# A change to a kernel

A Trainium2 kernel in Tile. Each change is traced through the code before it is run; then its result is given, and at the end why.

## The inputs

From the reference program:

~~~python
D_MODEL = 1024
BATCH = 1
SEQ = 2048
DEPTH = 1
N_MIXERS = 3
HEAD_DIM = 64
N_HEADS = D_MODEL // HEAD_DIM
REL_BUCKETS = 32
REL_MAX_DIST = 2048
Q_BLOCK = 128
LN_EPS = 1e-5
GLA_HEADS = 4
GLA_DK = D_MODEL // 2 // GLA_HEADS
GLA_DV = D_MODEL // GLA_HEADS
GLA_GATE_RANK = 16
GLA_TAU = 16.0
GLA_CHUNK = 64
GLA_IN = 2 * GLA_HEADS * GLA_DK + 2 * GLA_HEADS * GLA_DV + GLA_GATE_RANK
NSA_KV_GROUPS = 4
NSA_Q_PER_KV = N_HEADS // NSA_KV_GROUPS
CMP_LEN = 32
CMP_STRIDE = 16
CMP_HIDDEN = 256
SEL_LEN = 64
SEL_TOP = 16
WIN_LEN = 512
NSA_IN = N_HEADS * HEAD_DIM + 6 * NSA_KV_GROUPS * HEAD_DIM + 3 * N_HEADS
DIL_GROUPS = ((128, 1), (512, 4), (2048, 16))
DIL_IN = len(DIL_GROUPS) * 3 * N_HEADS * HEAD_DIM
D_FF = 2816
CONV_W = 3
DN_ALPHA = (2 * DEPTH) ** 0.25
DN_BETA = (8 * DEPTH) ** -0.25
kernel_name = "hybrid_gla_nsa_dilated_deepnorm"
_drawn_inputs = setup_inputs
def setup_inputs(seed: int = 0) -> dict:
    key = jax.random.key(seed)
    keys = iter(jax.random.split(key, 32))
    def nrm(shape, std):
        return std * jax.random.normal(next(keys), shape, jnp.float32)
    n_a, n_b, n_c = (len(range(m, DEPTH, N_MIXERS)) for m in range(N_MIXERS))
    D = D_MODEL
    hd = N_HEADS * HEAD_DIM
    return {
        'x': nrm((BATCH, SEQ, D), 1.0),
        'c': nrm((BATCH, D), 1.0),
        'rel_table': nrm((REL_BUCKETS, N_HEADS), 0.5),
        'mod_w': nrm((DEPTH, 2, D, 3 * D), 0.5 * D ** -0.5),
        'mod_b': nrm((DEPTH, 2, 3 * D), 0.02),
        'ln_g': 1.0 + nrm((DEPTH, 2, D), 0.02),
        'ln_b': nrm((DEPTH, 2, D), 0.02),
        'gla_w_in': nrm((n_a, D, GLA_IN), D ** -0.5),
        'gla_w_a2': nrm((n_a, GLA_GATE_RANK, GLA_HEADS * GLA_DK), GLA_GATE_RANK ** -0.5),
        'gla_b_a': nrm((n_a, GLA_HEADS * GLA_DK), 0.1),
        'gla_norm_g': 1.0 + nrm((n_a, GLA_DV), 0.02),
        'gla_w_o': nrm((n_a, GLA_HEADS * GLA_DV, D), DN_BETA * (GLA_HEADS * GLA_DV) ** -0.5),
        'nsa_w_in': nrm((n_b, D, NSA_IN), D ** -0.5),
        'nsa_cmp_pe': nrm((n_b, 2, CMP_LEN, HEAD_DIM), 0.1),
        'nsa_cmp_w1': nrm((n_b, 2, CMP_LEN * HEAD_DIM, CMP_HIDDEN), (CMP_LEN * HEAD_DIM) ** -0.5),
        'nsa_cmp_b1': nrm((n_b, 2, CMP_HIDDEN), 0.02),
        'nsa_cmp_w2': nrm((n_b, 2, CMP_HIDDEN, HEAD_DIM), CMP_HIDDEN ** -0.5),
        'nsa_w_o': nrm((n_b, hd, D), DN_BETA * hd ** -0.5),
        'dil_w_in': nrm((n_c, D, DIL_IN), D ** -0.5),
        'dil_w_o': nrm((n_c, hd, D), DN_BETA * hd ** -0.5),
        'ffn_w_up': nrm((DEPTH, D, 2 * D_FF), D ** -0.5),
        'ffn_conv_w': nrm((DEPTH, CONV_W, D_FF), CONV_W ** -0.5),
        'ffn_conv_b': nrm((DEPTH, D_FF), 0.02),
        'ffn_w_down': nrm((DEPTH, D_FF, D), DN_BETA * D_FF ** -0.5),
    }
def setup_inputs(seed=0):
    import zlib
    import numpy as np
    out = dict(_drawn_inputs(seed))
    spreads = {}
    factors = {'gla_b_a': 3.161, 'gla_norm_g': 21.464, 'ffn_conv_b': 8.0}
    for name, (base, spread) in spreads.items():
        noise = np.random.default_rng([zlib.crc32(name.encode()), seed]).standard_normal(out[name].shape)
        drawn = base * np.exp(spread * noise) if base else spread * noise
        out[name] = __import__('jax').numpy.asarray(drawn.astype(out[name].dtype))
    for name, factor in factors.items():
        out[name] = (out[name] * factor).astype(out[name].dtype)
    return out
~~~

## The kernel

This version passes the check below. Parts that the changes do not touch are left out, as marked.

~~~python
from contextlib import ExitStack
import concourse.bass as bass
import concourse.tile as tile
from concourse import mybir
from concourse.masks import make_identity
from concourse._compat import with_exitstack
F32 = mybir.dt.float32
F32R = mybir.dt.float32r
U32 = mybir.dt.uint32
AF = mybir.ActivationFunctionType
ALU = mybir.AluOpType
PSUM = bass.MemoryType.PSUM
DRAM = bass.MemoryType.DRAM
P = 128
D = 1024
S = 2048
KT = D // P
NH = 4
DV = 256
TB = 512
NTB = S // TB
CH = 64
DFF = 2816
NJ = DFF // P
HALF = 1024
NP = NJ // 2
AHEAD = 2
SPIN = (20, 6, 9)
KEEP = [2] * 10 + [1] * 4 + [0] * 10 + [1] * 8
ALPHA = 2.0 ** 0.25
EPS = 1e-5
QSCALE = 128 ** -0.5
@with_exitstack
def kernel_body(
    ctx: ExitStack,
    tc: tile.TileContext,
    x: bass.AP,
    xT: bass.AP,
    cT: bass.AP,
    mws: bass.AP,
    mwg: bass.AP,
    mbs: bass.AP,
    mbg: bass.AP,
    lncol: bass.AP,
    lnrow: bass.AP,
    wab: bass.AP,
    wa: bass.AP,
    wa2: bass.AP,
    ba: bass.AP,
    ng: bass.AP,
    wup: bass.AP,
    cw: bass.AP,
    cb: bass.AP,
    wdn: bass.AP,
    out: bass.AP,
):
    nc = tc.nc
    load = nc.sync.dma_start
    store = nc.sync.dma_start
    const = ctx.enter_context(tc.tile_pool(name="const", bufs=1))
    smp = ctx.enter_context(tc.tile_pool(name="smp", bufs=6))
    rawp = ctx.enter_context(tc.tile_pool(name="rawp", bufs=4))
    hlp = ctx.enter_context(tc.tile_pool(name="hlp", bufs=4))
    t2p = ctx.enter_context(tc.tile_pool(name="t2p", bufs=5))
    zp = ctx.enter_context(tc.tile_pool(name="zp", bufs=4))
    ps = ctx.enter_context(tc.tile_pool(name="ps", bufs=1, space=PSUM))
    dram = ctx.enter_context(tc.tile_pool(name="dram", bufs=1, space=DRAM))
    def order(later, earlier):
        tc.add_manual_dep(later.ins, earlier.ins.name,
                          mybir.DependencyInfo(mybir.DependencyClass.NoSync, mybir.DependencyReason.DATA),
                          reason="issue order")
    def load_later(dst, src):
        order(load(dst, src), stream_loads[-1])
    def psum(tag, bufs=1):
        return ps.tile([P, 512], F32, tag=tag, name="ps_" + tag, bufs=bufs)
    def raw_tile(name="raw"):
        return rawp.tile([P, 1024], F32, tag="raw", name=name)
    def z_tile(name="z"):
        return zp.tile([P, 1024], F32, tag="z", name=name)
    turn = [0]
    def hl_tile(tag=None):
        if tag is None:
            tag = ("h0", "h1", "h2", "h2")[turn[0] % 4]
            turn[0] += 1
        return hlp.tile([P, 2, 1024], F32R, tag=tag, name="hl", bufs=2 if tag == "h2" else 1)
    def act_tile(name):
        return actp.tile([P, 2, 512], F32R, tag="act", name=name)
    def split(h, l, src, lsrc=None):
        if "last" in accs:
            order(nc.scalar.copy(h, src), accs["last"])
        else:
            nc.scalar.copy(h, src)
        return nc.vector.tensor_tensor(l, src if lsrc is None else lsrc, h.bitcast(F32), op=ALU.subtract)
    def mm3(po, a, b, first, last, resumed=False):
        nc.tensor.matmul(po, a[0], b[0], start=first, stop=False, skip_group_check=resumed)
        nc.tensor.matmul(po, a[0], b[1], start=False, stop=False, skip_group_check=resumed)
        return nc.tensor.matmul(po, a[1], b[0], start=False, stop=last, skip_group_check=resumed)
    stream = []
    issued = []
    stream_loads = []
    taken = [0]
    ahead = [0]
    loaded = []
    accs = {}
    def load_unit():
        raw = raw_tile()
        stream_loads.append(load(raw, stream[len(stream_loads)][0]))
        loaded.append(raw)
    def issue(n):
        while len(issued) < min(n, len(stream)):
            src, fold, keep_in, kept = stream[len(issued)]
            if kept is not None:
                hl = hl_tile()
                stream_loads.append(load(hl.bitcast(F32), kept))
                issued.append(hl)
                continue
            if not loaded:
                load_unit()
            raw = loaded.pop(0)
            if fold is not None:
                fold(raw)
            hl = hl_tile()
            split(hl[:, 0], hl[:, 1], raw)
            if keep_in is not None:
                store(keep_in, hl.bitcast(F32))
            issued.append(hl)
    def unit():
        n = taken[0]
        taken[0] += 1
        issue(n + 1 + ahead[0])
        return issued[n]
    c_sb = const.tile([P, KT], F32, name="c_sb")
    load(c_sb, cT)
    mbs_sb = const.tile([P, 2, KT, 2], F32, name="mbs_sb")
    load(mbs_sb, mbs)
    cs = const.tile([P, KT], F32, name="cs")
    nc.scalar.activation(cs, c_sb, AF.Silu)
    nc.vector.tensor_scalar(mbs_sb[:, :, :, 1], mbs_sb[:, :, :, 1], 1.0, None, op0=ALU.add)
    ones = const.tile([P, P], F32, name="ones")
    nc.vector.memset(ones, 1.0)
    one = ones[:, 0:1]
    still = const.tile([P, 256], F32R, name="still")
    nc.vector.memset(still.bitcast(F32), 1.0)
    mhalf = const.tile([P, 4], F32, name="mhalf")
    nc.vector.memset(mhalf, -0.5)
    def rsqrt_eps(o, i):
        nc.gpsimd.tensor_scalar(o, i, EPS, None, op0=ALU.add)
        nc.gpsimd.tensor_tensor(o, o, mhalf[:, 0:o.shape[1]], op=ALU.pow)
    ident = const.tile([P, P], F32, name="ident")
    make_identity(nc, ident)
    maskf = const.tile([P, P], F32, name="maskf")
    nc.gpsimd.memset(maskf, 1.0)
    nc.gpsimd.affine_select(out=maskf, in_=maskf, pattern=[[1, P]], compare_op=ALU.is_ge, fill=0.0,
                            base=0, channel_multiplier=-1)
    mask = maskf.bitcast(U32)
    md = const.tile([P, 2, KT, 2], F32, name="md")
    lnc = const.tile([P, 2, KT], F32, name="lnc")
    ba_sb = const.tile([P, NH], F32, name="ba_sb")
    ng_sb = const.tile([P, 2], F32, name="ng_sb")
    cw_sb = const.tile([P, NJ, 3], F32, name="cw_sb")
    cb_sb = const.tile([P, NJ], F32, name="cb_sb")
    halo = const.tile([P, NJ, 2], F32, name="halo")
    A2 = const.tile([P, KT], F32, name="A2")
    B2 = const.tile([P, KT], F32, name="B2")
    zn_d = [dram.tile([P, D], F32, name=f"zn_d{i}") for i in range(S // P)]
    hc_d = [[dram.tile([P, NP, 512], F32, name=f"hc_d{h}_{i}") for i in range(7)] for h in range(2)]
    wc_d = [dram.tile([P, NP, 512], F32, name=f"wc_d{i}") for i in range(7)]
    wh_d = [dram.tile([P, 2, 1024], F32, name=f"wh_d{j}") for j in range(NJ)]
    ws_d = [dram.tile([P, 2, 512], F32, name=f"ws_d{j}") for j in range(NJ)]
    xt_d = [[[dram.tile([P, 1024], F32, name=f"xt_d{h}_{i}_{r}") for r in range(2)] for i in range(7)] for h in range(2)]
    wq_d = [dram.tile([P, 2, 1024], F32, name=f"wq_d{n}") for n in range(32)]
    xm2_d = [[dram.tile([P, 2, TB], F32, name=f"xm2_d{t}_{k}") for k in range(4)] for t in range(NTB)]
    G2_d = dram.tile([P, D], F32, name="G2_d")
    def mod_cols(s, pr, qs, raws=None, after=None, rows=range(KT)):
        if raws is None:
            raws = {}
            for q in qs:
                raws[q] = raw_tile("mraw")
                load(raws[q], mws[s, pr, q])
        for dk in rows:
            if dk // 2 not in qs:
                continue
            wk = raws[dk // 2][:, dk % 2 * 512:dk % 2 * 512 + 512]
            sc = cs[:, dk:dk + 1]
            if dk == 0:
                accs[s, pr] = t2p.tile([P, 512], F32, tag="t2", name="macc")
                i = nc.vector.tensor_scalar(accs[s, pr], wk, sc, None, op0=ALU.mult)
                if after is not None:
                    order(i, after)
            else:
                acc = accs[s, pr]
                accs["last"] = nc.vector.scalar_tensor_tensor(acc, wk, sc, acc, op0=ALU.mult, op1=ALU.add)
    def mod_rows_pe(pr, raws, rows, pm):
        for c in range(4):
            for dk in rows:
                wk = raws[dk // 2][:, dk % 2 * 512 + c * P:dk % 2 * 512 + c * P + P]
                mm = nc.tensor.matmul(pm[:, 4 + c:5 + c], wk, cs[:, dk:dk + 1], start=dk == rows[0], stop=dk == rows[-1])
        return mm
    def mod_fin(s, pr, pm=None):
        acc = accs.pop((s, pr))
        o = md[:, s, 2 * pr:2 * pr + 2]
        b = mbs_sb[:, s, 2 * pr:2 * pr + 2]
        if pm is None:
            pm = psum("w", 4)
        else:
            nc.vector.tensor_tensor(o, pm[:, 4:8].rearrange("p (k c) -> p k c", k=2), b, op=ALU.add)
            b = o
        for c in range(4):
            mm = nc.tensor.matmul(pm[:, c:c + 1], acc[:, c * P:c * P + P], one, start=True, stop=True)
        nc.vector.tensor_tensor(o, pm[:, 0:4].rearrange("p (k c) -> p k c", k=2), b, op=ALU.add)
        return mm
    def gate_step(s, dk, gs):
        if dk == 0:
            gs["acc"] = actp.tile([P, D], F32, tag="act", name="gacc")
        acc = gs["acc"]
        raw = raw_tile("graw")
        load(raw, mwg[s, dk])
        if dk == 0:
            nc.vector.tensor_scalar(acc, raw, cs[:, 0:1], None, op0=ALU.mult)
        else:
            nc.vector.scalar_tensor_tensor(acc, raw, cs[:, dk:dk + 1], acc, op0=ALU.mult, op1=ALU.add)
    def gate_end(s, G, gs):
        load(G, mbg[s:s + 1].partition_broadcast(P))
        for hf in range(2):
            pm = psum("w", 4)
            sl = slice(hf * 512, hf * 512 + 512)
            nc.tensor.matmul(pm, ones, gs["acc"][:, sl], start=True, stop=True)
            nc.vector.scalar_tensor_tensor(G[:, sl], pm, 1.0, G[:, sl], op0=ALU.add, op1=ALU.add)
    X_AT = ((0, 0), (1, 0), (1, 1), (0, 1))
    def x_raw(hf, n, pr, r):
        half, b = X_AT[n]
        load(r, xm2_d[2 * hf + b][2 * half + pr].rearrange("p k t -> p (k t)"))
    def x_pre(hf, pr):
        b11, b21, b22, b12 = [z_tile("xp") for _ in range(4)]
        for n, r in ((0, b11), (3, b12), (2, b22), (1, b21)):
            x_raw(hf, n, pr, r)
        sub = lambda o, a, b: nc.vector.tensor_tensor(o, a, b, op=ALU.subtract)
        sub(b11, b12, b11)
        store(xt_d[hf][4][pr], b11)
        sub(b12, b22, b12)
        store(xt_d[hf][6][pr], b12)
        sub(b22, b22, b11)
        store(xt_d[hf][5][pr], b22)
        sub(b21, b21, b22)
        store(xt_d[hf][3][pr], b21)
    PROD = (0, 1, 5, 6, 4, 3, 2)
    def u_tile(up, name="U"):
        return up.tile([P, 1032], F32, tag="U", name=name, bufs=2)
    def x_stage(up, hf, i):
        raws = []
        for pr in range(2):
            if hf == 0 and i in PROD[:4]:
                r = u_tile(up, "xs")[:, 0:1024]
            else:
                r = z_tile("xs")
            if i < 3:
                x_raw(hf, i, pr, r)
# ... lines 258 to 261 left out
    def x_tile(pool, i):
        tag = "xa" if i in PROD[:4] else "xb"
        return pool.tile([P, 2, 1024], F32R, tag=tag, name="xc", bufs=8 if tag == "xa" else 6)
    def x_fill(pool, X, i, raws, tiles=()):
        X[i] = []
        for pr in range(2):
            t = tiles[pr] if tiles else x_tile(pool, i)
            split(t[:, 0], t[:, 1], raws[pr])
            for k in range(2):
                X[i].append((t[:, 0, k * 512:k * 512 + 512], t[:, 1, k * 512:k * 512 + 512]))
    steps = {}
    pos = [0]
    def at_unit(u, fn, *a):
        steps.setdefault(u, []).append((fn, a))
    def tick():
        u = pos[0]
        pos[0] += 1
        for fn, a in steps.pop(u, []):
            fn(*a)
    pad = ctx.enter_context(tc.tile_pool(name="pad", bufs=1, side="right"))
    pad.tile([P, 56], F32, name="pad")
    gp = ctx.enter_context(tc.tile_pool(name="gp", bufs=1, side="right"))
    if True:
        abx, actx = ExitStack(), ExitStack()
        ab = abx.enter_context(tc.tile_pool(name="ab", bufs=1, reuse_waits="tile"))
        actp = actx.enter_context(tc.tile_pool(name="actp", bufs=16, side="right", reuse_waits="tile"))
        xrow = x.rearrange("(t p) d -> t p d", p=P)
        def make_xm(tb):
            xm = []
            for pr in range(4):
                raw = raw_tile("xraw")
                load(raw, xT[tb, pr])
                for k in range(2):
                    kt = 2 * pr + k
                    r = raw[:, k * 512:k * 512 + 512]
                    nc.vector.tensor_scalar(r, r, md[:, 0, kt, 1:2], md[:, 0, kt, 0:1], op0=ALU.mult, op1=ALU.add)
                    t = act_tile("xm")
                    split(t[:, 0], t[:, 1], r)
                    xm.append(t)
            return xm
        G1 = gp.tile([P, D], F32, tag="G", name="G1")
        def fold_G1(half):
            def f(raw):
                rv = raw.rearrange("p (k c) -> p k c", k=2)
                g = G1[:, None, half * 512:half * 512 + 512].to_broadcast([P, 2, 512])
                nc.gpsimd.tensor_tensor(rv, rv, g, op=ALU.mult)
            return f
        start = {}
        def start_loads(pr):
            w = [actp.tile([P, 1024], F32, tag="act", name="mraw") for q in range(4)]
            for q in range(4):
                load(w[q], mws[0, pr, q])
            xr = z_tile("xraw")
            load(xr, xT[0, pr])
            start[pr] = w, xr
        for n in (4, 5, 0, 1, 2, 3, *range(6, 32)):
            stream.append((wab[n], None if n < 24 else fold_G1((n - 24) // 4), wq_d[n] if KEEP[n] == 0 else None, None))
        start_loads(0)
        war = t2p.tile([P, KT, 16], F32, tag="t2", name="war")
        load(war, wa)
        for n in range(3):
            load_unit()
        start_loads(1)
        def spin(n, pm, after=None):
            for _ in range(n):
                mm = nc.tensor.matmul(pm[:, 256:512], still[:, 0:P], still, start=True, stop=True)
                if after is not None:
                    order(mm, after)
                after = mm
            return after
        pm0 = psum("w", 4)
        spin(SPIN[0], pm0)
        mod_cols(0, 0, range(4), start[0][0], rows=range(5))
        acc_last = accs["last"]
        spin(SPIN[1], pm0, mod_rows_pe(0, start[0][0], (5, 6, 7), pm0))
        load(ba_sb, ba)
        load(ng_sb, ng)
        waw = ab.tile([P, KT, 96], F32R, name="waw")
        for r in range(3):
            order(nc.scalar.copy(waw[:, :, r * 32:r * 32 + 16], war), acc_last)
            nc.vector.tensor_tensor(waw[:, :, r * 32 + 16:r * 32 + 32], war,
                                    waw[:, :, r * 32:r * 32 + 16].bitcast(F32), op=ALU.subtract)
        w2s = ab.tile([96, 512], F32R, name="w2s")
        def make_w2s():
            w2r = t2p.tile([96, 512], F32, tag="t2", name="w2r")
            load(w2r, wa2)
            order(nc.scalar.copy(w2s, w2r), accs["last"])
            nc.vector.tensor_tensor(w2s[64:96], w2r[64:96], w2s[64:96].bitcast(F32), op=ALU.subtract)
        smask = ab.tile([P, TB], F32, name="smask")
        nc.vector.memset(smask, 1.0)
        nc.vector.memset(smask.rearrange("p (c t) -> p c t", t=CH)[:, :, 0:1], 0.0)
        attm = [ab.tile([P, 2, P], F32, name=f"attm{i}") for i in range(2)]
        for t in attm:
            nc.vector.memset(t, 0.0)
        S32 = ab.tile([P, NH, DV], F32, name="S32")
        Shl = [None] * NH
        def mod2():
            nc.vector.tensor_tensor(A2, lnc[:, 0], md[:, 1, :, 1], op=ALU.mult)
            nc.vector.tensor_tensor(B2, lnc[:, 1], md[:, 1, :, 1], op=ALU.mult)
            nc.vector.tensor_tensor(B2, B2, md[:, 1, :, 0], op=ALU.add)
        for tb in range(1, NTB):
            for n in range(32):
                fold = None if n < 24 else fold_G1((n - 24) // 4)
                if KEEP[n] < tb:
                    stream.append((wab[n], None, None, wq_d[n]))
                else:
                    stream.append((wab[n], fold, wq_d[n] if KEEP[n] == tb else None, None))
        silu_done = []
        exp_done = []
        def decays(A3):
            ld = nc.scalar.preload_act_table_set("natural_log_exp_and_others")
            if silu_done:
                order(ld, silu_done[-1])
            res = []
            for h in range(NH):
                lg = psum("w", 4)
                nc.tensor.matmul(lg, w2s[:, h * P:h * P + P], A3, start=True, stop=True)
                bah = ba_sb[:, h:h + 1]
                az = t2p.tile([P, TB], F32, tag="t2", name="az")
                i0 = nc.scalar.activation(az, lg, AF.Abs, bias=bah)
                if h == 0:
                    order(ld, i0)
                mn = t2p.tile([P, TB], F32, tag="t2", name="mn")
                nc.vector.tensor_scalar(mn, lg, bah, 0.0, op0=ALU.add, op1=ALU.min)
                order(nc.scalar.activation(az, az, AF.Exp, scale=-1.0), ld)
                nc.scalar.activation(az, az, AF.Ln, bias=1.0)
                nc.vector.tensor_tensor(mn, mn, az, op=ALU.subtract)
                nc.vector.tensor_tensor_scan(az, smask, mn, 0.0, op0=ALU.mult, op1=ALU.add)
                E1 = ab.tile([P, TB], F32, tag="E", name="E1", bufs=8)
                E2 = ab.tile([P, TB], F32, tag="E", name="E2", bufs=8)
                nc.scalar.activation(E1, az, AF.Exp, scale=1.0 / 16.0)
                exp_done.append(nc.scalar.activation(E2, az, AF.Exp, scale=-1.0 / 16.0))
                el = smp.tile([P, 3, 4], F32, tag="el", name="el", bufs=6)
                ev = E1.rearrange("p (s c t) -> p s c t", s=4, c=2)
                nc.gpsimd.tensor_copy(el[:, 0], ev[:, :, 0, CH - 1])
                nc.gpsimd.tensor_copy(el[:, 2], ev[:, :, 1, CH - 1])
                nc.gpsimd.tensor_tensor(el[:, 1], el[:, 0], el[:, 2], op=ALU.mult)
                res.append((E1, E2, el))
            return res
        def mm_a(pa, xm, kts):
            for kt in kts:
                nc.tensor.matmul(pa[0:96], waw[:, kt], xm[kt][:, 0], start=kt == 0, stop=False)
                nc.tensor.matmul(pa[0:96], waw[:, kt], xm[kt][:, 1], start=False, stop=kt == KT - 1)
        def evac_a(pa):
            A3 = t2p.tile([96, TB], F32R, tag="t2", name="A3")
            nc.scalar.copy(A3, pa[0:96])
            nc.vector.tensor_tensor(A3[32:64], pa[32:64], A3[32:64].bitcast(F32), op=ALU.subtract)
            return A3
        def gemm_a(xm):
            pa = psum("w", 4)
            mm_a(pa, xm, range(KT))
            return evac_a(pa)
        def gemm_start():
            banks = [psum("mm", 4) for _ in range(4)]
            pq, pk, pa = psum("w", 4), psum("w", 4), psum("w", 4)
            fw = []
            xm = []
            def acc(pr, after):
                mod_cols(0, pr, range(4), start[pr][0], after)
            def make(pr):
                mm = mod_fin(0, pr, pm0 if pr == 0 else None)
                if pr == 0:
                    spin(SPIN[2], pm0, mm)
                for kt in (2 * pr, 2 * pr + 1):
                    r = start[pr][1][:, kt % 2 * 512:kt % 2 * 512 + 512]
                    nc.scalar.activation(r, r, AF.Identity, bias=md[:, 0, kt, 0:1], scale=md[:, 0, kt, 1:2])
                    t = act_tile("xm")
                    done = split(t[:, 0], t[:, 1], r)
                    xm.append(t)
                return done
            fw.append(unit())
            done = make(0)
            accs["last"] = done
            fw.append(unit())
            issue(3)
            for pr in range(4):
                if pr < 3:
                    load_unit()
                    if pr < 2:
                        start_loads(pr + 2)
                    acc(pr + 1, done)
                for po, w in ((pq, fw[0]), (pk, fw[1])):
                    wv = w.rearrange("p s (k c) -> p s k c", k=KT)
                    for kt in (2 * pr, 2 * pr + 1):
                        mm3(po, (wv[:, 0, kt], wv[:, 1, kt]), (xm[kt][:, 0], xm[kt][:, 1]), kt == 0, kt == KT - 1)
                if pr < 3:
                    done = make(pr + 1)
                mm_a(pa, xm, (2 * pr, 2 * pr + 1))
                if pr == 2:
                    make_w2s()
                if pr < 3:
                    issue(4 + pr)
                v_part(banks, pr, xm)
            accs.clear()
            ahead[0] = AHEAD
            issue(6 + AHEAD)
            v = evac_v(banks)
            for _ in range(4):
                tick()
            return xm, evac_a(pa), v, pq, pk
        def v_part(banks, u, xm):
            w = unit()
            wv = w.rearrange("p s (k c) -> p s k c", k=2)
            for t in range(4):
                tk = slice(t * P, t * P + P)
                for k in range(2):
                    kt = 2 * u + k
                    mm3(banks[t], (xm[kt][:, 0, tk], xm[kt][:, 1, tk]), (wv[:, 0, k], wv[:, 1, k]),
                        kt == 0, kt == KT - 1)
        def evac_v(banks):
            v = []
            for t in range(4):
                vt = act_tile("v")
                split(vt[:, 0], vt[:, 1], banks[t])
                v.append(vt)
            return v
        def gemm_v(xm, tick):
            banks = [psum("mm", 4) for _ in range(4)]
            for u in range(4):
                v_part(banks, u, xm)
                if u < 3:
                    tick()
            v = evac_v(banks)
            tick()
            return v
        def gemm_f(xm):
            w = unit()
            wv = w.rearrange("p s (k c) -> p s k c", k=KT)
            po = psum("mm", 4)
            for kt in range(KT):
                mm3(po, (wv[:, 0, kt], wv[:, 1, kt]), (xm[kt][:, 0], xm[kt][:, 1]), kt == 0, kt == KT - 1)
            return po
        def gemm_q(xm, E, tick, pq=None):
            E1, E2, el = E
            pq = gemm_f(xm) if pq is None else pq
            Q32 = ab.tile([P, 4, 192], F32, tag="Q32", name="Q32")
            qv = pq.rearrange("p (s c t) -> p s c t", s=4, c=2)
            ev = E1.rearrange("p (s c t) -> p s c t", s=4, c=2)
# ... lines 500 to 503 left out
            Q = ab.tile([P, 2, 4, 192], F32R, tag="Q", name="Q", bufs=2)
            split(Q[:, 0], Q[:, 1], Q32)
            tick()
            return Q
        def gemm_k(xm, E, tick, pk=None):
            E1, E2, el = E
            pk = gemm_f(xm) if pk is None else pk
            KI32 = t2p.tile([P, TB], F32, tag="t2", name="KI32")
            nc.vector.tensor_tensor(KI32, pk, E2, op=ALU.mult)
            KI = zp.tile([P, 2, 512], F32R, tag="z", name="KI")
            split(KI[:, 0], KI[:, 1], KI32)
            kk = KI32.rearrange("p (s c t) -> p s c t", s=4, c=2)
            for c in range(2):
# ... lines 517 to 520 left out
        def gemm_r(xm, tick):
            pr = gemm_f(xm)
            t = ab.tile([P, TB], F32, tag="sr", name="sr", bufs=4)
            a = nc.scalar.activation(t, pr, AF.Silu)
            order(a, exp_done[-1])
            silu_done.append(a)
            tick()
            return t
        def head_a(H):
# ... lines 530 to 532 left out
            KTt = zp.tile([P, 2, 512], F32R, tag="z", name="KTt")
            split(KTt[:, 0], KTt[:, 1], pt)
            H["KT"] = KTt
            KI, Q = H["KI"], H["Q"]
            H["at"] = []
            for g in range(2):
# ... lines 539 to 548 left out
                at = ab.tile([P, 2, 2, P], F32R, tag="at", name="at", bufs=2)
                split(at[:, 0], at[:, 1], am)
                H["at"].append(at)
        def head_b(H):
# ... lines 553 to 555 left out
            for g in range(2):
                pst = psum("w", 4)
                for i in range(2):
                    s = 2 * g + i
                    H["S"].append(Shl[h])
                    if H["last"] and s == 3:
                        continue
                    tk = slice(s * P, s * P + P)
                    po = pst[:, i * DV:i * DV + DV]
                    mm3(po, (KTt[:, 0, tk], KTt[:, 1, tk]), (v[s][:, 0, vs], v[s][:, 1, vs]), True, True)
                for i in range(2):
                    s = 2 * g + i
                    if H["last"] and s == 3:
                        continue
                    po = pst[:, i * DV:i * DV + DV]
# ... lines 571 to 575 left out
                    st1 = ab.tile([P, 2, DV], F32R, tag="Shl", name="Shl", bufs=8)
                    split(st1[:, 0], st1[:, 1], S32[:, h])
                    Shl[h] = st1
                    if i == 0:
                        H["S"][-1] = st1
        def head_c(H):
            h, v, Q = H["h"], H["v"], H["Q"]
            vs = slice((h % 2) * DV, (h % 2) * DV + DV)
            on = zp.tile([P, 4, DV], F32, tag="z", name="on")
            ss = smp.tile([P, 4], F32, tag="ss", name="ss")
            for g in range(2):
# ... lines 587 to 595 left out
                sq = t2p.tile([P, DV], F32, tag="t2", name="sq")
                for i in range(2):
                    s = 2 * g + i
                    nc.scalar.activation(sq, po[:, i * DV:i * DV + DV], AF.Square, scale=1.0 / 16.0,
                                         accum_out=ss[:, s:s + 1])
                gs = slice(2 * g, 2 * g + 2)
                rsqrt_eps(ss[:, gs], ss[:, gs])
                for i in range(2):
                    s = 2 * g + i
                    nc.scalar.activation(on[:, s], po[:, i * DV:i * DV + DV], AF.Copy, scale=ss[:, s:s + 1])
            H["on"] = on
        def head_d(H):
            on = H["on"]
            for e in range(2):
                pt = psum("w", 4)
                for s in range(4):
                    nc.tensor.transpose(pt[:, s * P:s * P + P], on[:, s, e * P:e * P + P], ident)
                sr = H["sr"][e]
                nc.vector.scalar_tensor_tensor(sr, pt, ng_sb[:, e:e + 1], sr, op0=ALU.mult, op1=ALU.mult)
                gt = act_tile("gated")
                split(gt[:, 0], gt[:, 1], sr)
                H["gated"].append(gt)
        def load_z(tb):
            zs = []
            for t in range(4):
                z = z_tile()
                load(z, xrow[tb * 4 + t])
                zs.append(z)
            return zs
        def out_proj(tb, half, gated, zs, tick):
            cs_ = slice(half * 512, half * 512 + 512)
            banks = [psum("mm", 4) for _ in range(4)]
            for u in range(4):
                w = unit()
                wv = w.rearrange("p s (k c) -> p s k c", k=2)
                for t in range(4):
                    tk = slice(t * P, t * P + P)
                    for k in range(2):
                        kt = 2 * u + k
                        mm3(banks[t], (gated[kt][:, 0, tk], gated[kt][:, 1, tk]), (wv[:, 0, k], wv[:, 1, k]),
                            kt == 0, kt == KT - 1)
                if u < 3:
                    tick()
# ... lines 639 to 645 left out
        def ln1_out(tb, zs, kts, after=None):
            for kt in kts:
                pt = psum("w", 4)
                for t in range(4):
                    tr = nc.tensor.transpose(pt[:, t * P:t * P + P], zs[t][:, kt * P:kt * P + P], ident)
                    if after is not None:
                        order(tr, after)
                xt = t2p.tile([P, TB], F32, tag="t2", name="xt")
                if after is not None:
                    nc.scalar.activation(xt, pt, AF.Identity, bias=B2[:, kt:kt + 1], scale=A2[:, kt:kt + 1])
                else:
                    nc.vector.tensor_scalar(xt, pt, A2[:, kt:kt + 1], B2[:, kt:kt + 1], op0=ALU.mult, op1=ALU.add)
                store(xm2_d[tb][kt // 2][:, kt % 2], xt)
        def normalise(z):
            st = smp.tile([P, 2, 6], F32, tag="bst", name="bst")
            for i in range(2):
                nc.vector.bn_stats(st[:, i], z[:, i * 512:i * 512 + 512])
            mv = smp.tile([P, 2], F32, tag="mv", name="mv")
            nc.vector.bn_aggr(mv, st)
            rs = smp.tile([P, 2], F32, tag="rs", name="rs")
            rsqrt_eps(rs[:, 0:1], mv[:, 1:2])
            nc.gpsimd.tensor_scalar(rs[:, 1:2], mv[:, 0:1], rs[:, 0:1], -1.0, op0=ALU.mult, op1=ALU.mult)
            nc.scalar.activation(z, z, AF.Identity, bias=rs[:, 1:2], scale=rs[:, 0:1])
        nxt = {}
        def next_xm(tb):
            nxt["xm"] = make_xm(tb)
        def next_a():
            nxt["A3"] = gemm_a(nxt["xm"])
        def next_decays():
            nxt["E"] = decays(nxt["A3"])
        gs1, gs2 = {}, {}
        def gate2():
            G2t = actp.tile([P, D], F32, tag="act", name="G2t")
            gate_end(1, G2t, gs2)
            store(G2_d, G2t)
            load(cw_sb, cw)
            load(cb_sb, cb)
        for tb in range(NTB):
            last = tb + 1 == NTB
            b = 32 * tb
            gated = []
            Hs = [dict(h=h, last=last, gated=gated) for h in range(NH)]
            for i, u in ((0, 6), (1, 8), (2, 18), (3, 20)):
                at_unit(b + u, head_a, Hs[i])
# ... lines 690 to 708 left out
            if tb == 2:
                at_unit(b + 4, x_pre, 0, 0)
                at_unit(b + 13, x_pre, 0, 1)
            if not last:
                at_unit(b + 25, next_xm, tb + 1)
                at_unit(b + 28, next_a)
# ... lines 715 to 721 left out
            E = nxt["E"]
            for pr in range(2):
                v = v0 if pr == 0 else gemm_v(xm, tick)
                for h in (2 * pr, 2 * pr + 1):
                    H = Hs[h]
# ... lines 727 to 733 left out
            zs = load_z(tb)
            if not last:
                at_unit(b + 32 + 2, ln1_out, tb, zs, range(0, 4))
                at_unit(b + 32 + 3, ln1_out, tb, zs, range(4, 8))
            out_proj(tb, 0, gated, zs, tick)
            if last:
                abx.close()
                up = ctx.enter_context(tc.tile_pool(name="up", bufs=1, reuse_waits="tile"))
# ... lines 742 to 745 left out
            out_proj(tb, 1, gated, zs, tick)
            if last:
                zs_last = zs
            else:
                xm = nxt["xm"]
        actx.close()
    def mmk(po, w, x, first):
        n = len(w)
        for k in range(n):
            mm = mm3(po, w[k], x[k], first and k == 0, k == n - 1, not first)
        return mm
    def add(eng, o, a, b, op=ALU.add):
        return eng.tensor_tensor(o, a, b, op=op)
    SUB = ALU.subtract
    ur = ctx.enter_context(tc.tile_pool(name="ur", bufs=1, side="right", reuse_waits="tile"))
    if True:
        lo, hi = slice(0, 512), slice(512, 1024)
        def w_load(hf, j):
            wu, wg = raw_tile("wu"), raw_tile("wg")
            load(wu, wup[2 * j])
            load(wg, wup[2 * j + 1])
            return dict(hf=hf, j=j, wu=wu, wg=wg)
        def w_sums1(W):
            if W["hf"] == 0:
                W["s3"] = t2p.tile([P, 512], F32, tag="t2", name="s3")
                add(nc.vector, W["s3"], W["wu"][:, lo], W["wg"][:, lo], SUB)
            add(nc.vector, W["wg"][:, lo], W["wg"][:, lo], W["wg"][:, hi])
        def w_h0(W):
            W["h0"] = hl_tile("h0")
            split(W["h0"][:, 0], W["h0"][:, 1], W["wu"])
        def w_sums2(W):
            if W["hf"] == 0:
                add(nc.vector, W["wu"][:, lo], W["wg"][:, lo], W["wu"][:, lo], SUB)
                add(nc.vector, W["wu"][:, hi], W["wu"][:, hi], W["wu"][:, lo], SUB)
        def w_h2(W):
            W["h2"] = hl_tile("h2")
            if W["hf"] == 0:
                split(W["h2"][:, 0], W["h2"][:, 1], W["wu"])
                store(wh_d[W["j"]], W["h2"].bitcast(F32))
            else:
                load(W["h2"].bitcast(F32), wh_d[W["j"]])
        def w_h3(W):
            W["h3"] = ur.tile([P, 2, 512], F32R, tag="h3", name="h3")
            if W["hf"] == 0:
                split(W["h3"][:, 0], W["h3"][:, 1], W["s3"])
                store(ws_d[W["j"]], W["h3"].bitcast(F32))
            else:
                load(W["h3"].bitcast(F32), ws_d[W["j"]])
        def w_h1(W):
            W["h1"] = hl_tile("h1")
            split(W["h1"][:, 0], W["h1"][:, 1], W["wg"])
        WHERE = (("h0", 0), ("h0", 1), ("h2", 1), ("h1", 1), ("h1", 0), ("h2", 0), ("h3", 0))
        def prod(st, i, po, first):
            h, half = WHERE[i]
            t = st["W"][h]
            w = [(t[:, 0, half * 512 + k * P:half * 512 + k * P + P],
                  t[:, 1, half * 512 + k * P:half * 512 + k * P + P]) for k in range(4)]
            mm = mmk(po, w, st["X"][i], first)
            if st["refill"] is not None:
                x_fill(up if i in PROD[:4] else ur, st["refill"], i, ahead_x.pop(0))
                if len(nextx) > 0:
                    ahead_x.append(x_stage(up, 1, nextx.pop(0)))
            return mm
        def keep(po, name):
            t = t2p.tile([P, 512], F32, tag="t2", name=name)
            return t, nc.scalar.copy(t, po)
        def hid_tile(name):
            return ur.tile([P, 512], F32, tag="hid", name=name, bufs=6)
        def conv_a(U, b, j):
            ct = hid_tile("ct")
            o = 512 * b
            nc.scalar.activation(ct, U[:, o + 2:o + 514], AF.Identity, bias=cb_sb[:, j:j + 1], scale=cw_sb[:, j, 2:3])
            return ct
        def conv_b(ct, U, b, j):
            o = 512 * b
            for i in (1, 0):
                nc.vector.scalar_tensor_tensor(ct, U[:, o + i:o + i + 512], cw_sb[:, j, i:i + 1], ct,
                                               op0=ALU.mult, op1=ALU.add)
        def silu(ct, after):
            a = nc.scalar.activation(ct, ct, AF.Silu)
            if after is not None:
                order(a, after)
        held = []
        def hid_out(hf, j, h0, h1):
            m = j // 2
            o = hc_d[hf]
            if j % 2 == 0:
                store(o[0][:, m], h0)
                held.append((h0, h1))
                return
            a11, a21 = held.pop()
            a12, a22 = h0, h1
            store(o[1][:, m], a12)
            store(o[3][:, m], a22)
# ... lines 840 to 845 left out
        def hid_late():
            if late:
                o, m, a11, a12, a22 = late.pop()
                add(nc.vector, a22, a22, a11, SUB)
                store(o[5][:, m], a22)
                add(nc.vector, a12, a12, a22, SUB)
                store(o[2][:, m], a12)
        wd = []
        def down_fold(m):
            for n in range(2):
                r = z_tile("wd")
                load(r, wdn[2 * m + n])
                wd.append(r)
            for r in wd:
                add(nc.vector, r, r, G2, ALU.mult)
        def down_sums(m):
# ... lines 862 to 866 left out
            t3 = t2p.tile([P, 512], F32, tag="t2", name="wt3")
# ... lines 868 to 875 left out
        def prev_gate(p):
            prod(p, 3, p["pa"], False)
            add(nc.vector, p["h0"], p["h0"], p["pa"], ALU.mult)
        def prev_up(p):
            prod(p, 2, p["pc"], False)
            add(nc.vector, p["U"][:, 514:1026], p["pc"], p["u2"])
            if p["hf"] == 0:
                nc.gpsimd.tensor_copy(halo[:, p["j"]], p["U"][:, 1024:1026])
            p["h1"] = conv_a(p["U"], 1, p["j"])
        def prev_end(p, after):
            silu(p["h1"], after)
            add(nc.vector, p["h1"], p["h1"], p["g1"], ALU.mult)
            hid_out(p["hf"], p["j"], p["h0"], p["h1"])
        W = w_load(0, 0)
        w_sums1(W)
# ... lines 891 to 895 left out
        for pr in range(2):
            t = x_tile(ur, 4)
            for k in range(2):
                r = hid_tile("xs")
                load(r, xt_d[0][4][pr][:, k * 512:k * 512 + 512])
                h = t[:, :, k * 512:k * 512 + 512]
                split(h[:, 0], h[:, 1], r)
                X0[4].append((h[:, 0], h[:, 1]))
        def start_rest(last_mm):
            ln1_out(NTB - 1, zs_last, range(8), last_mm)
            for i in (3, 2):
                x_fill(ur, X0, i, x_stage(up, 0, i))
        nextx, ahead_x = list(PROD), []
        todo = {6: [(x_pre, 1, 0)], 9: [(x_pre, 1, 1)]}
        G2 = gp.tile([P, D], F32, tag="G", name="G2")
        load(G2, G2_d)
        prev = None
        for n in range(2 * NJ):
# ... lines 914 to 931 left out
            U = st["U"] = u_tile(up)
# ... lines 933 to 938 left out
            add(nc.vector, U[:, 2:514], pb, p1)
            st["h0"] = conv_a(U, 0, j)
            if Wn is not None:
                w_h0(Wn)
            conv_b(st["h0"], U, 0, j)
            prod(st, 5, pa, False)
            st["u2"], u2i = keep(pa, "u2")
            silu(st["h0"], u2i)
            if Wn is not None:
                w_sums2(Wn)
# ... lines 949 to 952 left out
            if prev is not None:
                conv_b(prev["h1"], prev["U"], 1, prev["j"])
            prod(st, 6, pa, False)
            u3, u3i = keep(pa, "u3")
# ... lines 957 to 971 left out
        prev_up(prev)
        conv_b(prev["h1"], prev["U"], 1, prev["j"])
        prev_end(prev, None)
        hid_late()
    outr = out.rearrange("(t p) d -> t p d", p=P)
    ORDER = (0, 1, 4, 5, 6, 3, 2)
    def row(i):
        if i < 2:
            r = gp.tile([P, D], F32, tag="G", name="row0") if i == 0 else ur.tile([P, D], F32, tag="h3", name="row1")
            load(r, lnrow[i:i + 1].partition_broadcast(P))
            nc.vector.tensor_scalar(r, r, ALPHA, None, op0=ALU.mult)
            return r
        hs = []
        for half in range(2):
            hs.append(ur.tile([P, 512], F32, tag="hid", name=f"row{i}", bufs=6))
            load(hs[-1], lnrow[i:i + 1, half * 512:half * 512 + 512].partition_broadcast(P))
        return hs
# ... lines 989 to 991 left out
    def d_load():
        p, i, g = groups[len(dloaded)]
        n = min(2, NP - g)
        got = []
        for d in (hc_d[p][i], wc_d[i]):
            flip[0] += 1
            r = raw_tile() if flip[0] % 2 else z_tile("draw")
            load(r[:, 0:n * 512], d[:, g:g + n].rearrange("p a c -> p (a c)"))
            got.append(r)
        dloaded.append((n, got))
    def d_split():
        n, raws = dloaded[len(dready)]
        got = []
        for k, r in enumerate(raws):
            if len(dready) % 3 == 2 and len(dready) > 2:
                use = hl_tile()
            else:
                use = up.tile([P, 2, 1024], F32R, tag="xa", name="dhl", bufs=8)
            split(use[:, 0, 0:n * 512], use[:, 1, 0:n * 512], r[:, 0:n * 512])
            got.append(use)
        dready.append(got)
    def d_get(q):
        while len(dloaded) < min(q + 4, len(groups)):
            d_load()
        while len(dready) < min(q + 3, len(groups)):
            d_split()
        return dready[q]
    acc, acct = {}, {}
    def init_acc(p, b, t):
        if t % 2 == 0:
            acct[p, b, t // 2] = ur.tile([P, 2, D], F32, tag="xb", name="acc", bufs=6)
        a = acct[p, b, t // 2][:, t % 2]
        load(a, zn_d[p * 8 + b * 4 + t])
        nc.vector.tensor_tensor(a, a, rows[0], op=ALU.mult)
        nc.vector.tensor_tensor(a, a, rows[1], op=ALU.add)
        acc[p, b, t] = a, smp.tile([P, 4], F32, tag="lsm", name="lsm", bufs=15)
    def ln2(p, b, t):
        a, sm = acc.pop((p, b, t))
        nc.gpsimd.tensor_tensor(sm[:, 2:3], sm[:, 0:1], sm[:, 1:2], op=ALU.add)
        nc.gpsimd.tensor_scalar(sm[:, 2:3], sm[:, 2:3], -1.0 / D, None, op0=ALU.mult)
        sq = u_tile(up, "sq")
        nc.scalar.activation(sq[:, 0:1024], a, AF.Square, bias=sm[:, 2:3], accum_out=sm[:, 3:4])
        ys = []
        for half in range(2):
            cs_ = slice(half * 512, half * 512 + 512)
            y = t2p.tile([P, 512], F32, tag="t2", name="y")
# ... lines 1038 to 1047 left out
    INTO = {0: ("A", 0, 0, False), 1: ("C", 0, 0, True), 4: ("C", 1, 1, False), 5: ("A", 0, 1, False),
# ... lines 1049 to 1053 left out
    for p in range(2):
        bank = {"A": [None] * 4, "C": [None] * 4}
        for i in ORDER:
# ... lines 1057 to 1061 left out
            def mms(t, gi, got):
                n = min(2, NP - 2 * gi)
                h, w = got
                for k in range(n):
                    o = k * 512
                    mm3(bank[kind][t], (h[:, 0, o + t * P:o + t * P + P], h[:, 1, o + t * P:o + t * P + P]),
                        (w[:, 0, o:o + 512], w[:, 1, o:o + 512]),
                        fresh and gi == 0 and k == 0, gi == ng - 1 and k == n - 1, not fresh)
            def evict(t):
                a, sm = acc[p, b, t]
                acc_out = {"accum_out": sm[:, half:half + 1]} if whole else {}
                nc.vector.scalar_tensor_tensor(a[:, cs_], bank[kind][t], 1.0, a[:, cs_],
                                               op0=ALU.mult, op1=ALU.add, **acc_out)
                if outer:
                    ln2(p, b, t)
                elif i in (3, 2):
                    work.append((ln2, p, b, t))
# ... lines 1079 to 1113 left out
    for pr in range(2):
# ... lines 1115 to 1138 left out
def kernel(**inputs):
# ... lines 1140 to 1146 left out
    for name, a in _layout(inputs).items():
        a = _np.ascontiguousarray(a)
        arrays[f"in_{name}_dram"] = a
        args.append(nc.dram_tensor(f"in_{name}_dram", a.shape, _mybir.dt.from_np(a.dtype), kind="ExternalInput").ap())
    args.append(nc.dram_tensor("out_0_dram", (S, D), _mybir.dt.float32, kind="ExternalOutput").ap())
# ... lines 1152 to 1156 left out
~~~

## The check

Each version is built for the chip and then run in the instruction-level simulator with its race detector on. The run must end, and the outputs must be finite and agree with the reference within bounds. A version can fail by a data race, a semaphore race, a deadlock, NaN or inf, wrong values, a read of memory that it has not written, or a refusal by the build. The simulator fills memory that was never written with NaN and refuses most reads of bytes that still belong to an earlier tile. Tile gives a tile its slot at its first write; tiles of one tag take their slots in the order in which the code first writes them, while other ready work may be reordered; a deadlock over slots is found when the kernel is built.

## Change 1, to the kernel above

~~~diff
--- before.py
+++ after.py
@@ -25,7 +25,7 @@
 HALF = 1024
 NP = NJ // 2
 AHEAD = 2
-SPIN = (20, 6, 9)
+SPIN = (22, 3, 9)
 KEEP = [2] * 10 + [1] * 4 + [0] * 10 + [1] * 8
 ALPHA = 2.0 ** 0.25
 EPS = 1e-5
@@ -80,7 +80,7 @@
     turn = [0]
     def hl_tile(tag=None):
         if tag is None:
-            tag = ("h0", "h1", "h2", "h2")[turn[0] % 4]
+            tag = ("h0", "h1", "h2", "h2", "h2", "h2")[turn[0]] if turn[0] < 6 else ("h2", "h2", "h0", "h1")[turn[0] % 4]
             turn[0] += 1
         return hlp.tile([P, 2, 1024], F32R, tag=tag, name="hl", bufs=2 if tag == "h2" else 1)
     def act_tile(name):
@@ -120,7 +120,7 @@
             if fold is not None:
                 fold(raw)
             hl = hl_tile()
-            split(hl[:, 0], hl[:, 1], raw)
+            accs["hl"] = split(hl[:, 0], hl[:, 1], raw)
             if keep_in is not None:
                 store(keep_in, hl.bitcast(F32))
             issued.append(hl)
@@ -203,7 +203,8 @@
         if pm is None:
             pm = psum("w", 4)
         else:
-            nc.vector.tensor_tensor(o, pm[:, 4:8].rearrange("p (k c) -> p k c", k=2), b, op=ALU.add)
+            i = nc.vector.tensor_tensor(o, pm[:, 4:8].rearrange("p (k c) -> p k c", k=2), b, op=ALU.add)
+            order(i, accs["last"])
             b = o
         for c in range(4):
             mm = nc.tensor.matmul(pm[:, c:c + 1], acc[:, c * P:c * P + P], one, start=True, stop=True)
@@ -337,10 +338,11 @@
         load(ba_sb, ba)
         load(ng_sb, ng)
         waw = ab.tile([P, KT, 96], F32R, name="waw")
-        for r in range(3):
-            order(nc.scalar.copy(waw[:, :, r * 32:r * 32 + 16], war), acc_last)
-            nc.vector.tensor_tensor(waw[:, :, r * 32 + 16:r * 32 + 32], war,
-                                    waw[:, :, r * 32:r * 32 + 16].bitcast(F32), op=ALU.subtract)
+        def make_waw(after):
+            for r in range(3):
+                order(nc.scalar.copy(waw[:, :, r * 32:r * 32 + 16], war), after)
+                nc.vector.tensor_tensor(waw[:, :, r * 32 + 16:r * 32 + 32], war,
+                                        waw[:, :, r * 32:r * 32 + 16].bitcast(F32), op=ALU.subtract)
         w2s = ab.tile([96, 512], F32R, name="w2s")
         def make_w2s():
             w2r = t2p.tile([96, 512], F32, tag="t2", name="w2r")
@@ -424,7 +426,10 @@
                     spin(SPIN[2], pm0, mm)
                 for kt in (2 * pr, 2 * pr + 1):
                     r = start[pr][1][:, kt % 2 * 512:kt % 2 * 512 + 512]
-                    nc.scalar.activation(r, r, AF.Identity, bias=md[:, 0, kt, 0:1], scale=md[:, 0, kt, 1:2])
+                    if kt == 1:
+                        nc.vector.tensor_scalar(r, r, md[:, 0, kt, 1:2], md[:, 0, kt, 0:1], op0=ALU.mult, op1=ALU.add)
+                    else:
+                        nc.scalar.activation(r, r, AF.Identity, bias=md[:, 0, kt, 0:1], scale=md[:, 0, kt, 1:2])
                     t = act_tile("xm")
                     done = split(t[:, 0], t[:, 1], r)
                     xm.append(t)
@@ -433,19 +438,20 @@
             done = make(0)
             accs["last"] = done
             fw.append(unit())
+            make_waw(done)
             issue(3)
             for pr in range(4):
                 if pr < 3:
                     load_unit()
                     if pr < 2:
                         start_loads(pr + 2)
-                    acc(pr + 1, done)
+                    acc(pr + 1, accs["hl"])
                 for po, w in ((pq, fw[0]), (pk, fw[1])):
                     wv = w.rearrange("p s (k c) -> p s k c", k=KT)
                     for kt in (2 * pr, 2 * pr + 1):
                         mm3(po, (wv[:, 0, kt], wv[:, 1, kt]), (xm[kt][:, 0], xm[kt][:, 1]), kt == 0, kt == KT - 1)
                 if pr < 3:
-                    done = make(pr + 1)
+                    accs["last"] = make(pr + 1)
                 mm_a(pa, xm, (2 * pr, 2 * pr + 1))
                 if pr == 2:
                     make_w2s()
~~~

### Trace

1. The diff in order.
 - `SPIN` goes from 20/6 to 22/3; the third entry stays. It sets dummy matmul counts into `pm0[:, 256:512]`.
 - `hl_tile`: the default tag sequence changes (tags h0 and h1 with one slot each, h2 with two).
 - `issue`: saves the split's last instruction as `accs["hl"]`.
 - `mod_fin`: the vector add of `pm[:, 4:8]` gets an issue-order edge after `accs["last"]`.
 - `make_waw(after)`: wraps the writes of `waw` from `war`.
 - `make`: kt 1 does its scale and shift on the vector engine.
 - `gemm_start`: calls `make_waw(done)`; `acc` is ordered behind `accs["hl"]`; `accs["last"]` takes the result of `make(pr + 1)`.

2. SPIN: does the new count disturb an accumulation in `pm0`'s bank? The spins use `start=True`, which per the Trainium skill's PSUM page clears the has_written bits of the whole bank over the quadrants written, but not the data. The first 22 spins are traced before `mod_rows_pe`, need only `still`, and share that bank; the three later ones carry `after=mod_rows_pe(...)`, whose return is the last matmul of column c=3. Each column c accumulates rows 5, 6, 7 and is closed before the next begins. The three spins therefore follow all four groups, and the clear leaves `pm[:, 4:8]` data in place. The first 22 await only a memset, while rows 5 to 7 await the `mws` loads and `cs`. The counts add no new address. Closed: the reader `tensor_tensor(o, pm[:, 4:8]...)` follows in code on the same tile, so Tile waits for the PE.

3. Tags by hand. Turns 0 to 5 give h0, h1, h2, h2, h2, h2. From 6 on, `("h2","h2","h0","h1")[turn % 4]` gives 6:h0, 7:h1, 8:h2, 9:h2, 10:h0, and 127 (127 % 4 = 3): h1. The index of the first tuple never exceeds 5. Tile shape and slot counts are unchanged, so there is no growth in space.

4. Do four h2 tiles in a row deadlock on two slots? `fw[0]` is unit 0 (h0), `fw[1]` is unit 1 (h1); both are read through pr=3. `issue(3)` writes unit 2 (h2 slot 0); pr=0 `issue(4)` writes unit 3 (slot 1). At pr=1 `issue(5)` writes unit 4, which needs unit 2 released: its readers are `v_part(banks, 0, xm)`, already traced, needing only xm 0 and 1 and the mm banks. At pr=2 `issue(6)` writes unit 5 into unit 3's slot, released by `v_part` of pr=1. After the loop `issue(6 + AHEAD)` writes units 6 (h0) and 7 (h1), after the last reads of `fw`. No tile waits on a later reader here.

5. Steady state: taking unit n issues up to n+2. Unit n+2 takes the slot of unit n-2, whose matmuls are already traced. From 8 on, unit 8 takes unit 4's slot and 9 takes 5's; 10 takes 6's h0. Period four holds through block 3. In the down projection `d_split` takes two `hl_tile()` for groups 5, 8, 11 and so on, so pairs alternate h2,h2 and h0,h1 whichever comes first (128 is a multiple of 4, if the stream is the only untagged user before). With `q + 3` ready, group 5's readers precede group 8's split. The FFN uses named tags, unaffected. Closed.

6. `accs["hl"]`: is it written before it is read, and does it make a cycle? `acc(1, accs["hl"])` comes after `issue(3)`, so the value is unit 2's subtract. Unit 2's copy is ordered after `done` of `make(0)`. The macc 1 multiply follows it, then `make(1)`'s splits follow macc 1's last add, and `accs["last"]` becomes that `make`'s subtract. Unit 3's copy follows it. At pr=1 macc 2 follows unit 3, then make(2), then unit 4. At pr=2 macc 3 follows unit 4, which needs `v_part` of pr=0 through its slot, which needs unit 2 and xm 0, 1 only. Each edge points backward in code order. The edges are only issue order; data dependencies keep their own semaphores.

7. After the loop `accs.clear()` removes both keys. Later `issue` sets `accs["hl"]` again, but `split` tests only `"last" in accs`, and `accs.pop((s, pr))` uses tuple keys. Harmless.

8. `mod_fin`: does `accs["last"]` exist? Only `make(0)` passes `pm0`; `mod_cols(0, 0, ..., rows=range(5))` has set the key at dk 1 to 4. The add and that last add are both vector instructions, and the earlier one does not depend on the add. The column matmuls need the same `acc` anyway. No cycle.

9. `waw`: is it written before it is read? `mm_a(pa, xm, (0, 1))` at pr=0 comes after `make_waw(done)`. Each of the three r trips writes 32 columns, 0 to 95, as before. `war` was loaded before. Its t2 slot is now held longer: with five slots, the order is war, macc 0, macc 1, macc 2, macc 3, then `w2r`, which needs `war` released. Its readers wait on `done` of `make(0)` only, so the slot comes free. `done`, the subtract of xm 1, does not need `waw`. `gemm_a` of later blocks reads the same `waw`.

10. `make_w2s` at pr=2 orders its copy behind `make(3)`'s subtract, set earlier in that trip. Outside `make_w2s`, `w2s` is first read by `decays`, which takes `A3`, so after `gemm_start`.

11. kt 1 on vector: `tensor_scalar(r, r, md[..., 1:2], md[..., 0:1], mult, add)` has both [P,1] scalars in fp32, SBUF operands, identical in and out; it computes r*scale+shift as the Identity activation does. `md[:, 0, 0:2]` is written by `mod_fin(0, 0)` just before; the Trainium skill's VectorE page warns that a same-engine read-after-write needs a semaphore, which Tile generates from these tracked accesses. Its readers, the split, follow.

12. actp and raw slots: the first-write order is unchanged. start(3) takes start(0)'s slots after macc 0 and the matmuls of `mod_rows_pe`, and xm 4 and 5 take start(1)'s after macc 1. Raw slot 0 for unit 4 is freed by unit 0's split. PSUM tag w: pm0, pq, pk, pm of make(1), then pa in pm0's slot after its spins. Unchanged.

13. Weighing: the riskiest new access is unit 4's write to h2 at pr=1, closed by `v_part(banks, pr, xm)` of pr=0 standing before it without needing it. Next is the late `waw`, closed by `make_waw(done)` standing before `mm_a`. The left-out lines of out_proj and x_stage touch neither tag order nor `waw` as far as printed. No step found a fault; the forecast is a pass.

Verdict before the run: it passes the check (chance of passing: 92 in 100).

### Result

The version passed the check.

## Why change 1 passed

A near version deadlocked:

~~~text
DeadlockException: Deadlock detected!
Tile hl_539 (needed by I-540, InstTensorCopy from kernel.py::90) is waiting for a slot of tag 'h0' of pool 'hlp' (bufs=1); all of that tag's slots are held by hl_372.
Tile ps_mm_799 (needed by I-800, InstMatmult from kernel.py::95) is waiting for a slot of tag 'mm' of pool 'ps' (bufs=4); all of that tag's slots are held by ps_mm_365, ps_mm_366, ps_mm_367, ps_mm_368.
Tile graw_863 (needed by I-864, InstDMACopy from kernel.py::218) is waiting for a slot of tag 'raw' of pool 'rawp' (bufs=4); all of that tag's slots are held by graw_791, raw_488, raw_566, raw_794.
[cut]
~~~

From that version to this one:

~~~diff
--- before.py
+++ after.py
@@ -81,5 +81,5 @@
     def hl_tile(tag=None):
         if tag is None:
-            tag = ("h0", "h1", "h2", "h2")[turn[0] % 4]
+            tag = ("h0", "h1", "h2", "h2", "h2", "h2")[turn[0]] if turn[0] < 6 else ("h2", "h2", "h0", "h1")[turn[0] % 4]
             turn[0] += 1
         return hlp.tile([P, 2, 1024], F32R, tag=tag, name="hl", bufs=2 if tag == "h2" else 1)
~~~

The deciding rule comes from the code: a tile cannot take a slot whose release depends on work that is ordered behind that tile's own write. `hlp` gives `h0` one slot and `h2` two.

The risk is unit 4, written at pr=1 by `issue(4 + pr)`. `fw[0]`, unit 0, holds `h0` until the pq matmuls of pr=3, which need xm 6 and 7. Those come from `make(3)`, which needs the fourth accumulator. Its start is ordered by `acc(pr + 1, accs["hl"])` at pr=2, behind unit 4's split.

With `("h0", "h1", "h2", "h2")[turn[0] % 4]`, unit 4 asks for `h0` and the ring closes. The message fits: hl_539 wants tag 'h0', held by hl_372. These are likely unit 4 and unit 0, since the message does not name units. The waits on 'mm' and 'raw' are likely consequences.

The new line gives turns 2 to 5 all `h2`. Unit 4 then needs only unit 2's slot, freed by `v_part(banks, pr, xm)` at pr=0, which uses xm 0 and 1. Unit 6 is the next to take `h0`, after the loop.

The earlier passing kernel had the old tags, but its `acc(pr + 1, done)` tied the accumulator to `make`, not to the unit's split, so unit 4 could wait harmlessly.

The trace in hindsight. The forecast was right. Step 4 decided it: with the first six turns h0, h1, h2, h2, h2, h2, unit 4 waits for unit 2, not for `fw[0]`. Step 6 supplied the other half, the chain through `accs["hl"]`. No step that the verdict rests on is false. Step 9 says more than the code shows where it has `w2r` need `war` released: any free slot of the tag would serve, and macc 0's is freed by the column matmuls of `make(0)`. Step 5's account of the down projection assumes that the stream is the only earlier untagged user, and its `d_get` calls are not printed. The pass settles the slot doubt for these tags in the build; it settles nothing about the chip.

To carry over. When a change orders new work behind a tile's write, find which earlier tile holds that tile's slot and check that its last reader does not depend on the newly ordered work. Backward-pointing order edges alone do not exclude a ring closed by a slot.
